# Rotary half-swap moved from SyncE DMAs to ScalarE copies, with its placement in the scalar program and its semaphore counts

A Trainium2 kernel in raw Bass, reviewed for correctness before it was run.

## The reference

~~~python
import jax, jax.numpy as jnp
from jax import lax
import numpy as np
D_MODEL = 1024
BATCH = 1
SEQ = 512
DEPTH = 2
HEAD_DIM = 64
GRID_W = 64
NA_HEADS = 4
NA_WIN_ROWS = 8
NA_WIN_COLS = 16
DIL_HEADS = 6
DIL_PATTERNS = ((128, 1), (512, 4), (2048, 16))
DIL_Q_BLOCK = 128
CONV_CH = 384
CONV_WIDTH = 31
ROPE_THETA = 10000.0
NORM_EPS = 1e-6
NEG_INF = -1e30
NA_W = NA_HEADS * HEAD_DIM
DIL_W = DIL_HEADS * HEAD_DIM
D_MIX = NA_W + DIL_W + CONV_CH
D_IN = 4 * NA_W + 4 * DIL_W + 3 * CONV_CH
kernel_name = "hybrid_na_dilated_conformer_block"
def rms_norm(x, g):
    xf = x.astype(jnp.float32)
    y = xf * lax.rsqrt(jnp.mean(xf * xf, axis=-1, keepdims=True) + NORM_EPS)
    return (y * g.astype(jnp.float32)).astype(x.dtype)
def rotary(x, pos):
    half = HEAD_DIM // 2
    inv_freq = jnp.power(ROPE_THETA, -jnp.arange(half, dtype=jnp.float32) * 2.0 / HEAD_DIM)
    ang = pos.astype(jnp.float32)[:, None] * inv_freq[None, :]
    cos = jnp.cos(ang)[None, :, None, :]
    sin = jnp.sin(ang)[None, :, None, :]
    xf = x.astype(jnp.float32)
    x1, x2 = xf[..., :half], xf[..., half:]
    return jnp.concatenate([x1 * cos - x2 * sin, x2 * cos + x1 * sin], axis=-1).astype(x.dtype)
def neighbourhood_attention(q, k, v, rpb):
    B, S, H, dh = q.shape
    rows = S // GRID_W
    kh = min(NA_WIN_ROWS, rows)
    kw = NA_WIN_COLS
    def to_grid(t):
        return t.reshape(B, rows, GRID_W, H, dh).transpose(1, 0, 3, 2, 4)
    qg, kg, vg = to_grid(q), to_grid(k), to_grid(v)
    cols = np.arange(GRID_W)
    col_start = np.clip(cols - kw // 2, 0, GRID_W - kw)
    col_idx = col_start[:, None] + np.arange(kw)[None, :]
    col_off = col_idx - cols[:, None] + (NA_WIN_COLS - 1)
    bias_cols = rpb[:, :, col_off]
    scale = HEAD_DIM ** -0.5
    def row_step(args):
        q_row, r = args
        r0 = jnp.clip(r - kh // 2, 0, rows - kh)
        k_rows = lax.dynamic_slice_in_dim(kg, r0, kh, axis=0)
        v_rows = lax.dynamic_slice_in_dim(vg, r0, kh, axis=0)
        k_win = k_rows[:, :, :, col_idx]
        v_win = v_rows[:, :, :, col_idx]
        row_off = r0 + jnp.arange(kh) - r + (NA_WIN_ROWS - 1)
        bias = bias_cols[:, row_off].transpose(0, 2, 1, 3)
        s = jnp.einsum('bhcd,ibhcjd->bhcij', q_row, k_win).astype(jnp.float32) * scale
        s = s + bias[None].astype(jnp.float32)
        p = jax.nn.softmax(s.reshape(B, H, GRID_W, kh * kw), axis=-1)
        p = p.reshape(B, H, GRID_W, kh, kw).astype(v.dtype)
        return jnp.einsum('bhcij,ibhcjd->bhcd', p, v_win)
    out = lax.map(row_step, (qg, jnp.arange(rows)))
    return out.transpose(1, 0, 3, 2, 4).reshape(B, S, H * dh)
def dilated_attention(q, k, v):
    B, S, H, dh = q.shape
    nblk = S // DIL_Q_BLOCK
    kt = k.transpose(0, 2, 1, 3)
    vt = v.transpose(0, 2, 1, 3)
    qb = q.transpose(0, 2, 1, 3).reshape(B, H, nblk, DIL_Q_BLOCK, dh).transpose(2, 0, 1, 3, 4)
    offsets = [d * np.arange(-((w // 2) // d), (w // 2) // d + 1) for (w, d) in DIL_PATTERNS]
    scale = HEAD_DIM ** -0.5
    def block_step(args):
        q_blk, start = args
        pos = start + jnp.arange(DIL_Q_BLOCK)
        outs, lses = [], []
        for off in offsets:
            idx = pos[:, None] + off[None, :]
            valid = (idx >= 0) & (idx < S)
            idx_c = jnp.clip(idx, 0, S - 1)
            k_sel = jnp.take(kt, idx_c, axis=2)
            v_sel = jnp.take(vt, idx_c, axis=2)
            s = jnp.einsum('bhqd,bhqnd->bhqn', q_blk, k_sel).astype(jnp.float32) * scale
            s = jnp.where(valid, s, NEG_INF)
            lse = jax.nn.logsumexp(s, axis=-1, keepdims=True)
            p = jnp.exp(s - lse).astype(v.dtype)
            outs.append(jnp.einsum('bhqn,bhqnd->bhqd', p, v_sel).astype(jnp.float32))
            lses.append(lse)
        wts = jax.nn.softmax(jnp.stack(lses, axis=0), axis=0)
        return jnp.sum(wts * jnp.stack(outs, axis=0), axis=0).astype(q.dtype)
    out = lax.map(block_step, (qb, jnp.arange(nblk) * DIL_Q_BLOCK))
    return out.transpose(1, 0, 3, 2, 4).reshape(B, S, H * dh)
def conformer_conv(a, b, w_dw, b_dw, ln_g, ln_b, w_pw, b_pw):
    u = a * jax.nn.sigmoid(b)
    y = lax.conv_general_dilated(
        u, w_dw[:, None, :].astype(u.dtype), window_strides=(1,),
        padding=[(CONV_WIDTH // 2, CONV_WIDTH // 2)],
        dimension_numbers=('NWC', 'WIO', 'NWC'), feature_group_count=CONV_CH) + b_dw
    yf = y.astype(jnp.float32)
    mu = jnp.mean(yf, axis=-1, keepdims=True)
    var = jnp.mean(jnp.square(yf - mu), axis=-1, keepdims=True)
    yn = ((yf - mu) * lax.rsqrt(var + NORM_EPS) * ln_g.astype(jnp.float32) + ln_b.astype(jnp.float32)).astype(u.dtype)
    return jax.nn.silu(yn) @ w_pw + b_pw
def hybrid_layer(x, g, w_in, rpb, w_dw, b_dw, ln_g, ln_b, w_pw, b_pw, w_out, pos):
    B, S, _ = x.shape
    h = rms_norm(x, g)
    z = h @ w_in
    splits = [int(s) for s in np.cumsum([NA_W] * 4 + [DIL_W] * 4 + [CONV_CH] * 2)]
    aq, ak, av, ag, bq, bk, bv, bg, ca, cb, cg = jnp.split(z, splits, axis=-1)
    def heads(t, n):
        return t.reshape(B, S, n, HEAD_DIM)
    ya = neighbourhood_attention(heads(aq, NA_HEADS), heads(ak, NA_HEADS), heads(av, NA_HEADS), rpb)
    ya = ya * jax.nn.silu(ag)
    yb = dilated_attention(rotary(heads(bq, DIL_HEADS), pos), rotary(heads(bk, DIL_HEADS), pos),
                           heads(bv, DIL_HEADS))
    yb = yb * jax.nn.silu(bg)
    yc = conformer_conv(ca, cb, w_dw, b_dw, ln_g, ln_b, w_pw, b_pw) * jax.nn.silu(cg)
    return x + jnp.concatenate([ya, yb, yc], axis=-1) @ w_out
def setup_inputs(seed: int = 0) -> dict:
    key = jax.random.key(seed)
    ks = jax.random.split(key, 13)
    f32 = jnp.float32
    x = jax.random.normal(ks[0], (BATCH, SEQ, D_MODEL), f32)
    norm_g = 1.0 + 0.01 * jax.random.normal(ks[1], (DEPTH, D_MODEL), f32)
    w_in = jax.random.normal(ks[2], (DEPTH, D_MODEL, D_IN), f32) * D_MODEL ** -0.5
    na_rpb = 0.02 * jax.random.normal(ks[3], (DEPTH, NA_HEADS, 2 * NA_WIN_ROWS - 1, 2 * NA_WIN_COLS - 1), f32)
    conv_w = jax.random.normal(ks[4], (DEPTH, CONV_WIDTH, CONV_CH), f32) * CONV_WIDTH ** -0.5
    conv_b = 0.01 * jax.random.normal(ks[5], (DEPTH, CONV_CH), f32)
    conv_ln_g = 1.0 + 0.01 * jax.random.normal(ks[6], (DEPTH, CONV_CH), f32)
    conv_ln_b = 0.01 * jax.random.normal(ks[7], (DEPTH, CONV_CH), f32)
    pw_w = jax.random.normal(ks[8], (DEPTH, CONV_CH, CONV_CH), f32) * CONV_CH ** -0.5
    pw_b = 0.01 * jax.random.normal(ks[9], (DEPTH, CONV_CH), f32)
    w_out = jax.random.normal(ks[10], (DEPTH, D_MIX, D_MODEL), f32) * D_MIX ** -0.5
    final_g = 1.0 + 0.01 * jax.random.normal(ks[11], (D_MODEL,), f32)
    return {"x": x, "norm_g": norm_g, "w_in": w_in, "na_rpb": na_rpb, "conv_w": conv_w,
            "conv_b": conv_b, "conv_ln_g": conv_ln_g, "conv_ln_b": conv_ln_b, "pw_w": pw_w,
            "pw_b": pw_b, "w_out": w_out, "final_g": final_g}
def reference(x, norm_g, w_in, na_rpb, conv_w, conv_b, conv_ln_g, conv_ln_b, pw_w, pw_b, w_out, final_g):
    pos = jnp.arange(x.shape[1])
    h = x
    for l in range(DEPTH):
        h = hybrid_layer(h, norm_g[l], w_in[l], na_rpb[l], conv_w[l], conv_b[l], conv_ln_g[l],
                         conv_ln_b[l], pw_w[l], pw_b[l], w_out[l], pos)
    return rms_norm(h, final_g)
_drawn_inputs = setup_inputs
def setup_inputs(seed=0):
    import zlib
    import numpy as np
    out = dict(_drawn_inputs(seed))
    spreads = {}
    factors = {'norm_g': 8.0,
     'na_rpb': 8.0,
     'conv_b': 8.0,
     'conv_ln_g': 8.0,
     'conv_ln_b': 8.0,
     'pw_b': 8.0,
     'final_g': 5.652}
    for name, (base, spread) in spreads.items():
        noise = np.random.default_rng([zlib.crc32(name.encode()), seed]).standard_normal(out[name].shape)
        drawn = base * np.exp(spread * noise) if base else spread * noise
        out[name] = __import__('jax').numpy.asarray(drawn.astype(out[name].dtype))
    for name, factor in factors.items():
        out[name] = (out[name] * factor).astype(out[name].dtype)
    return out
~~~

## The kernel before

This version passed the check below.

Parts that the change does not touch are left out, as marked.

~~~python
from contextlib import ExitStack
import numpy as np
import concourse.bass as bass
from concourse import mybir
F32 = mybir.dt.float32
F32R = mybir.dt.float32r
ALU = mybir.AluOpType
ACT = mybir.ActivationFunctionType
P = 128
SEQ = 512
D = 1024
DEPTH = 2
GRID_W = 64
ROWS = SEQ // GRID_W
HD = 64
NA_HEADS, DIL_HEADS = 4, 6
WIN_COLS = 16
PATTERNS = ((128, 1), (512, 4), (2048, 16))
CLASSES = PATTERNS[1][1]
REACH = PATTERNS[0][0] // 2
CONV_CH = 384
TAPS = 31
HALO = TAPS // 2
EPS = 1e-6
NEG = -1e30
KD = D // P
CT = CONV_CH // P
QT = SEQ // P
IN_TILES = [("cb", 0), ("bq", 0), ("ca", 0), ("bk", 0), ("cb", 1), ("ca", 1), ("bq", 1), ("cb", 2), ("bk", 1),
# ... lines 30 to 34 left out
PART_AT = {"aq": 0, "ak": 256, "av": 512, "ag": 768, "bq": 1024, "bk": 1408, "bv": 1792, "bg": 2176,
           "ca": 2560, "cb": 2944, "cg": 3328}
N_IN = len(IN_TILES)
PRE = 9
N_CH = N_IN + CT + KD
SPL = 5
RAW = 4
AHEAD = SPL - 2
CAST_AHEAD = SPL - 1
RAW_AHEAD = AHEAD + RAW
# ... lines 45 to 47 left out
PAIRS = 5
DPAIRS = DIL_HEADS // 2
UPP = 8
UNITS = PAIRS * UPP
LAG = 2
PROBS = LAG + 2
SLOTS = UNITS + LAG + 1
DUNITS = DPAIRS * UPP
LOCAL, BATCH = UNITS - DUNITS, 4
Y_OF_PAIR = [2, 3, 4, 0, 1]
K_ORDER = [2, 3, 4, 0, 5, 6, 7, 1]
NAW = 32
NA_LO = [0, 8, 24, 32]
NKEY = ROWS * NAW
BLK = 32
NA_STEP = P // 2
NA_BLOCKS = (SEQ - P) // NA_STEP + 1
PCLS = P // CLASSES
NEAR = 2 * P
DKEY = NEAR + P
NEAR_LO = [min(max(P * b - REACH, 0), SEQ - NEAR) // CLASSES for b in range(QT)]
assert BLK == PCLS and all(d == 1 or d % CLASSES == 0 for _, d in PATTERNS)
BIASES, BIAS_RING, BIAS_AT = UNITS - DUNITS, 6, 14
PREP = 8 + CT * TAPS + 4 * CT
P_G, P_W, P_B = 0, 8, 8 + CT * TAPS
P_LG, P_LB, P_PB = P_B + CT, P_B + 2 * CT, P_B + 3 * CT
TOGETHER = 2
PARTS = [(0, 0, 2), (1, 0, 2), (0, 2, 5), (1, 2, 5), (0, 5, KD), (1, 5, KD), (2, 0, KD // 2), (2, KD // 2, KD)]
FIRST = 3
ON_SCALAR = 1
PARTS_AT = {0: [0], 1: [1], 2: [2, 3], 5: [4, 5], KD: [6, 7]}
X_GROUPS = [(0, 1), (1, 2), (2, 3), (3, 5), (5, 6), (6, 8)]
X_ORDER = [list(range(KD))] + [[2, 3, 4, 0, 5, 6, 1, 7]] * (DEPTH - 1)
WARM = 10
EARLY = RAW_AHEAD
SUMS = [(0, 1, 0), (2, 3, 0), (4, 5, 0), (0, 2, 2), (6, 7, 0), (4, 6, 5), (0, 4, 6)]
COL_HALF, BC_HALF = (5, 2), (6, 3)
X_LATE = 6
W_BEFORE_Y = [1, 2]
LN_SUM, LN_MEAN, LN_COL, LN_BC, LN_SILU = 24, 25, 28, 30, 31
# ... lines 88 to 97 left out
def build(nc, xT, w_in, w_pw, w_out, prm, gfin, nabias, lncnt, rope, out):
    with ExitStack() as ctx:
        def sb(name, shape, dt=F32):
            return ctx.enter_context(nc.sbuf_tensor(name, shape, dt))
        def bank(name):
            return ctx.enter_context(nc.psum_tensor(name, [P, SEQ], F32))
        def sem(name):
            return ctx.enter_context(nc.semaphore(name))
# ... lines 106 to 117 left out
        v_way = nc.dram_tensor("v_way", (DEPTH, PAIRS, BLK, P // BLK, CLASSES * NA_BLOCKS * BLK), F32, kind="Internal").ap()
# ... lines 119 to 221 left out
        MISC_COL, MISC_BC = 0, 1
        MISC_MEAN, MISC_LCOL, MISC_LBC = 2, 3, 4
        MISC_L = 5
        PAIRS_BEFORE = [0, 0, 2, 3, 3]
        USES_BEFORE = [2, 2, 3, 5, 5]
        ROPES = 2 * DPAIRS
        ADD_L = (KD - 1) + 2 * (CT - 1)
        LN_ADDS = KD - 1 + CT - 1
        SQ_L = KD + CT
        STEPS = CT * (TAPS + 1)
# ... lines 232 to 256 left out
        TH_SEQ = [key for _, _, key in sorted(
            [(LN_SILU + 2 * j, 0, ("ln", j)) for j in range(CT)] +
            [(gate_at(c), 1, t) for c, t in enumerate(IN_TILES) if t[0][1] == "g"])]
        TH_L = len(TH_SEQ)
        Y_OF_GATE = {"ag": 0, "bg": 2, "cg": 5}
        def emptied(l, c):
            return ACC0 + N_CH * l + c + 1
        def x_tile(l, k):
# ... lines 265 to 267 left out
        def v_tile(g):
            return IN_TILES.index(("bv", g) if g < DPAIRS else ("av", g - DPAIRS))
        def rope_of(c):
            kind, j = IN_TILES[c]
            return 2 * j + (kind == "bk") if kind in ("bq", "bk") else None
# ... lines 273 to 276 left out
        SUM_AT = {sum_at(c): c for c, t in enumerate(IN_TILES) if t[0] in ("bq", "bk")}
        def tile_at(n):
            return PRE + n // 2, n % 2 == 1
        ROW_BANKS = [tuple(sc), (acc[0], acc[1], tp, misc)]
        ROW_PARTS = [(0, [0]), (0, [1]), (0, [2]), (0, [3]), (1, [0]), (1, [1]), (1, [2, 3])]
        LAST_PAIR = ROW_PARTS[2]
        LAST = DEPTH - 1
        OUT0 = N_IN + CT
        ROOTS = 2 * DEPTH
        QUADS = P // BLK
        V_STORED = 16 * QUADS
# ... lines 288 to 292 left out
        V_STORES = {2: 0, 12: 1, 16: 2, 23: 3, 31: 4}
        V_LOADS = {3: 0, 13: 1, 17: 2, 24: 3, 36: 4}
        X_TILES = [(0, KD // 2), (KD // 2, KD)]
        BY_SP = [QUADS // 2] * (LOCAL // BATCH - 1) + [QUADS - 1]
        P_MOVES = {30 + 4 * q + i: (q, i) for q in range(LOCAL // BATCH) for i in range(QUADS)}
        P_MOVED, P_MOVED_TOO = ([16 * QUADS * n for n in BY_SP], [16 * QUADS * (QUADS - n) for n in BY_SP])
        PV_LOCAL = 39
        X_BLOCKS = {26: 0}
        X_MOVES = {27 + i: (0, i) for i in range(QUADS)}
        X_MOVED = 16 * QUADS * QUADS
# ... lines 303 to 335 left out
        @block.sync
        def _(sp):
            def load(l, c):
                m = nth(l, c) - 1
                if l and c < RAW:
                    sp.wait_ge(tile_done, N_CH * (l - 1) + N_IN + CT + c + 1)
                elif RAW <= m < RAW + FIRST:
                    sp.wait_ge(part_lo, part_with(m - RAW, KD - 1))
                elif m >= RAW + FIRST:
                    sp.wait_ge(lo_ready, m - RAW + 1 - FIRST)
                sp.dma_start(raw[:, m % RAW, :, :], w_in[l, c]).then_inc(raw_in[m % RAW], 16)
            def load_next(l, c):
                f = follows(l, c + RAW_AHEAD)
                if f is not None and by_engines(f[1]):
                    load(*f)
            def load_part(i):
                c, part = part_of(i)
                sp.dma_start(raw[:, c, part, :], w_in[0, c][:, part, :]).then_inc(part_in[i], 16)
            def swap(l, r):
                sp.wait_ge(acc_free, emptied(l, IN_TILES.index(("bk" if r % 2 else "bq", r // 2))))
                for h in range(4):
                    o = 32 * (h ^ 1)
                    sp.dma_start(zsw[32 * h:32 * h + 32, :], zs[o:o + 32, :]).then_inc(swap_in, 16)
            def store_v(l, g):
                sp.wait_ge(v_blocks, PAIRS * l + g + 1)
                for i in range(QUADS):
                    n = v_columns(g)
                    sp.dma_start(v_way[l, g, :, i, 0:n], vB[BLK * i:BLK * (i + 1), 0:n]).then_inc(v_stored, 16)
            def load_v(l, g):
                sp.wait_ge(v_stored, V_STORED * (PAIRS * l + g + 1))
                if PAIRS * l + g >= 2:
                    sp.wait_ge(pv_done, PAIRS * l + max(g - 1, 0))
                for j in range(QUADS):
                    to = v[BLK * j:BLK * (j + 1), g % 2]
                    if g < DPAIRS:
                        t = v_way[l, g].rearrange("p i (r c) -> r p i c", r=CLASSES)[j]
                        sp.dma_start(to[:, :, :], t).then_inc(v_moved[g % 2], 16)
                        t = v_way[l, g].rearrange("p i (r m c) -> m p (i r) c", r=CLASSES, c=BLK)[j]
                        sp.dma_start(v_far[BLK * j:BLK * (j + 1), g % 2].rearrange("p i (r c) -> p (i r) c", r=CLASSES), t)\
                            .then_inc(v_moved[g % 2], 16)
                    else:
                        first = BLK * (j // 2)
                        t = v_way[l, g, :, :, 0:SEQ].rearrange("p i (z c) -> z p i c", z=2)[j % 2]
                        t = t[:, :, first:first + BLK * NA_BLOCKS]
                        sp.dma_start(to[:, :, 0:BLK * NA_BLOCKS], t).then_inc(v_moved[g % 2], 16)
            def move_p(l, q, i):
# ... lines 382 to 386 left out
            def move_x(half, i):
                n = KD // 2 * QT * BLK
                sp.wait_ge(x_blocks, KD // 2 * (half + 1))
                for j in range(QUADS):
                    sp.dma_start(x_turned(half)[BLK * j:BLK * (j + 1), i, :],
                                 ub[BLK * i:BLK * (i + 1), n * j:n * (j + 1)]).then_inc(x_moved, 16)
            def load_bias(l, b):
                m = BIASES * l + b
                if m >= BIAS_RING:
                    used = m - BIAS_RING
                    sp.wait_ge(m_ready, UNITS * (used // BIASES) + DUNITS + used % BIASES + 1)
                sp.dma_start(bias_of(m), nabias[l, b]).then_inc(bias_in[m % BIAS_RING], 16)
            for i, (first, end) in enumerate(X_GROUPS):
                for pt in PARTS_AT.get(first, ()):
                    if pt != ON_SCALAR:
                        load_part(pt)
                sp.dma_start(x[:, first:end, :], xT[:, first:end, :]).then_inc(x_in[i], 16)
            for pt in PARTS_AT[KD]:
                load_part(pt)
            sp.dma_start(cs[:, :, :], rope).then_inc(const_in, 16)
            load(0, 3)
            sp.dma_start(cnt[:, :], lncnt).then_inc(const_in, 16)
            for c in range(RAW, RAW_AHEAD):
                load(0, c)
            for l in range(DEPTH):
                for c in range(PRE):
                    if (r := rope_of(c)) is not None:
                        swap(l, r)
                    load_next(l, c)
                for n in range(UNITS):
                    c, ends = tile_at(n)
                    if ends and (r := rope_of(c)) is not None:
                        swap(l, r)
                    if BIAS_AT <= n < BIAS_AT + BIAS_RING:
                        load_bias(l, n - BIAS_AT)
                    if DUNITS + 2 <= n < DUNITS + 2 + BIASES - BIAS_RING:
                        load_bias(l, n - DUNITS - 2 + BIAS_RING)
                    if n in V_STORES:
                        store_v(l, V_STORES[n])
                    if n in V_LOADS:
                        load_v(l, V_LOADS[n])
                    if l == LAST and n in X_MOVES:
                        move_x(*X_MOVES[n])
                    if n in P_MOVES:
                        move_p(l, *P_MOVES[n])
                for n in range(UNITS, max(P_MOVES) + 1):
                    move_p(l, *P_MOVES[n])
                if l == LAST:
                    sp.wait_ge(tile_done, N_CH * LAST + OUT0 + KD // 2)
                    sp.wait_ge(m_ready, UNITS * DEPTH)
                    for i in range(QUADS):
                        move_x(1, i)
                        if i == 1:
# ... lines 440 to 451 left out
        def _(pe):
            def products(c, a_hi, a_lo, first=0, end=None, order=None, ready=None, used=None):
                slot, to, K = c % SPL, bank_of(c), rows_of(c)
                end = K if end is None else end
# ... lines 456 to 466 left out
            def open_tile(l, c):
# ... lines 468 to 476 left out
                else:
                    pe.wait_ge(acc_free, emptied(l, c - (4 if c in (4, 5) else 2)))
            def in_tile(l, c, first=0, end=KD, ready=None):
                if first == 0:
                    open_tile(l, c)
                elif l == 0 and c < FIRST:
                    pe.wait_ge(part_lo, part_with(c, first))
                products(c, act_hi, act_lo, first, end, order=X_ORDER[l], ready=ready)
            def first_products(i):
# ... lines 486 to 496 left out
            def row_products(half, kps):
                if kps[0] == 0 and half == 0:
                    pe.wait_ge(m_ready, UNITS * DEPTH)
                elif kps[0] == 0:
                    pe.wait_ge(pt_ready, DUNITS * DEPTH)
                    pe.wait_ge(pair_final, PAIRS * DEPTH)
                    pe.wait_ge(acc_free, emptied(LAST, N_IN + 2))
                ks = [2 * kp + kk for kp in kps for kk in range(2)]
                for i, a in ([(i, a) for a in range(QT) for i in ks] if ks[-1] == KD - 1 else
# ... lines 506 to 539 left out
            def scores(l, n):
                g, _, b = unit(n)
                if n % UPP == 0:
                    if g < DPAIRS:
                        pe.wait_ge(qk_ready, ROPES * l + 2 * (g + 1))
                    else:
                        pe.wait_ge(acc_free, emptied(l, IN_TILES.index(("ak", g - DPAIRS))))
                if n:
                    pe.wait_ge(m_ready, UNITS * l + n)
                def product(b, r, h, first, end, keys_of):
                    own, rows = slice(HD * h, HD * (h + 1)), slice(BLK * r, BLK * (r + 1))
                    return nc.tensor.matmul(sc[2 * (b % 2) + h][rows, first:end],
# ... lines 552 to 627 left out
            for l in range(DEPTH):
                if l == 0:
                    pe.wait_ge(acc_free, emptied(0, -2))
                    for i in range(KD):
                        first_products(i)
# ... lines 633 to 682 left out
        def _(act):
            def negate(l, c):
                K = rows_of(c)
                act.wait_ge(whi_in[c % SPL], landed(l, c))
                nc.scalar.activation(w_lo[:, c % SPL, 0:K, :], w_hi[:, c % SPL, 0:K, :].bitcast(F32), ACT.Copy,
                                     scale=-1.0).then_inc(neg_ready, 1)
            def split_hi(l, c):
                m = nth(l, c) - 1
                if N_CH * l + c >= SPL:
                    act.wait_ge(tile_done, N_CH * l + c - SPL + 1)
                act.wait_ge(raw_in[m % RAW], 16 * (m // RAW + (m % RAW >= FIRST)))
                nc.scalar.activation(w_hi[:, c % SPL, :, :], raw[:, m % RAW, :, :], ACT.Copy).then_inc(hi_ready, 1)
            def split_next(l, c):
                f = follows(l, c + AHEAD)
                if f is not None and (f[0] or f[1] >= EARLY):
                    (split_hi if by_engines(f[1]) else negate)(*f)
            def x_there(l, k):
                if l == 0:
                    act.wait_ge(x_in[next(i for i, (first, end) in enumerate(X_GROUPS) if first <= k < end)], 16)
                else:
                    act.wait_ge(acc_free, x_tile(l, k))
            def first_squares(i):
                nc.scalar.activation(y[:, i, :], x[:, X_ORDER[0][i], :], ACT.Square).then_inc(sq_ready, 1)
            def squares(l, i, k):
                x_there(l, k)
                if i >= 2:
                    act.wait_ge(add_done, ADD_L * l + max(1, i - 2))
                nc.scalar.activation(sq[:, i % 2, :], x[:, k, :], ACT.Square)\
                    .then_inc(sq_ready, 1)
            def ln_squares(l, j):
                act.wait_ge(misc_free, MISC_L * l + MISC_MEAN + 1)
                if j >= 2:
                    act.wait_ge(add_done, ADD_L * l + LN_ADDS + 1)
                nc.scalar.activation(sq[:, j % 2, :], y[:, KD - CT + j, :], ACT.Square).then_inc(sq_ready, 1)
            def x_hi(l, i):
                k = X_ORDER[l][i]
                x_there(l, k)
                if l:
                    if i < KD - 1:
                        act.wait_ge(act_used, (KD - 1) * (l - 1) + i + 1)
                    else:
                        act.wait_ge(tile_done, N_CH * l)
                nc.scalar.activation(act_hi[:, k, :], x[:, k, :], ACT.Copy,
                                     scale=par[:, P_G + k:P_G + k + 1]).then_inc(xhi_ready, 1)
            def tanh(l, key, src):
                i = TH_SEQ.index(key)
                act.wait_ge(th_used, TH_L * l + i)
                nc.scalar.activation(th[:, :], src, ACT.Tanh).then_inc(th_ready, 1)
            def exps(l, n):
                act.wait_ge(m_ready, UNITS * l + n + 1)
                nc.scalar.activation(p_of(n), p_of(n), ACT.Exp, scale=-1.0, bias=nmx[:, n % 4:n % 4 + 1],
                                     accum_out=den[:, n % 4:n % 4 + 1]).then_inc(e_ready, 1)
            def norm(l, n):
                act.wait_ge(r_ready, UNITS * l + n + 1)
                nc.scalar.activation(p_of(n), p_of(n), ACT.Copy, scale=rden[:, n % 4:n % 4 + 1]).then_inc(p_ready, 1)
            def empty_turn(l, n):
                g, h, b = unit(n)
                act.wait_ge(t_ready, DUNITS * l + n + 1)
                if n % UPP == 0 and g:
                    act.wait_ge(pv_done, PAIRS * l + g)
                nc.scalar.activation(pT[:, h, 0:DKEY // P, b * P:(b + 1) * P],
                                     tp[:, 0:DKEY].rearrange("p (k t) -> p k t", t=P), ACT.Copy).then_inc(pt_ready, 1)
            def y_hi(l, i):
                k = K_ORDER[i]
                if i == 0:
                    act.wait_ge(tile_done, N_CH * l + N_IN)
                if k >= KD - CT:
                    act.wait_ge(acc_free, emptied(l, N_IN + k - (KD - CT)))
                else:
                    act.wait_ge(pair_final, PAIRS * l + Y_OF_PAIR.index(k) + 1)
                nc.scalar.activation(act_hi[:, k, :], y[:, k, :], ACT.Copy).then_inc(yhi_ready, 1)
            def row_squares(a, half):
                act.wait_ge(row_ready, QT * half + a + 1)
                nc.scalar.activation(y[:, QT * half + a, :], res[:, 2 * a + half, :], ACT.Square,
                                     accum_out=ssum[:, QT * half + a:QT * half + a + 1]).then_inc(row_squared, 1)
            def row_scaled(a):
                act.wait_ge(row_gained, a + 1)
                act.wait_ge(pow_ready, ROOTS + a + 1)
                nc.scalar.activation(res[:, 2 * a, :], res[:, 2 * a, :], ACT.Copy,
                                     scale=rcol[:, a:a + 1]).then_inc(res_act, 1)
            def load_first(to, src, done):
                act.dma_start(to, src).then_inc(done, 16)
            c, part = part_of(ON_SCALAR)
            load_first(par[:, :], prm[0], par_in)
            load_first(raw[:, c, part, :], w_in[0, c][:, part, :], part_in[ON_SCALAR])
            act.wait_ge(consts, 2)
            nc.scalar.activation(th[:, 0:1], ones[:, 0:1], ACT.Copy).then_inc(tables, 1)
            def first_hi(i):
                c, part = part_of(i)
                act.wait_ge(part_in[i], 16)
                nc.scalar.activation(w_hi[:, c, part, :], raw[:, c, part, :], ACT.Copy).then_inc(part_hi, 1)
            for l in range(DEPTH):
                for i in range(KD):
                    for pt in PARTS_AT.get(i, ()) if l == 0 else ():
                        first_hi(pt)
                    if i == 0:
                        act.wait_ge(par_in, 16 * (l + 1))
                    x_hi(l, i)
                if l == 0:
                    for pt in PARTS_AT[KD]:
                        first_hi(pt)
                    for i in range(KD):
                        first_squares(i)
                    for c in range(FIRST, EARLY):
                        split_hi(0, c)
                else:
                    squares(l, KD - 1, KD - 1)
                for c in range(PRE):
                    split_next(l, c)
                    kind, j = IN_TILES[c]
                    if kind == "cb":
                        mid = u[:, j, HALO:HALO + SEQ]
                        act.wait_ge(acc_free, emptied(l, c))
                        nc.scalar.activation(mid, mid, ACT.Tanh).then_inc(cbt_ready, 1)
                for n in range(SLOTS):
                    if LAG < n <= DUNITS + LAG:
                        empty_turn(l, n - LAG - 1)
                    if n < UNITS:
                        exps(l, n)
                    if 0 < n <= UNITS:
                        norm(l, n - 1)
                    if n < UNITS:
                        if n % 2 == 0:
                            split_next(l, tile_at(n)[0])
                    elif n < SLOTS - 1:
                        split_next(l, N_IN + n - UNITS)
                    if n == LN_MEAN + 1:
                        for j in range(CT):
                            ln_squares(l, j)
                    j, phase = divmod(n - LN_SILU, 2)
                    if phase == 0 and 0 < j <= CT:
                        j -= 1
                        act.wait_ge(th_used, TH_L * l + TH_SEQ.index(("ln", j)) + 1)
                        nc.scalar.activation(s_hi[:, j, :], y[:, KD - CT + j, :], ACT.Copy).then_inc(shi_ready, 1)
                    j, phase = divmod(n - LN_SILU, 2)
                    if phase == 0 and 0 <= j < CT:
                        act.wait_ge(hn_ready, CT * (l + 1))
                        tanh(l, ("ln", j), y[:, KD - CT + j, :])
                    if n and n % 2 == 0 and n <= UNITS:
                        c = tile_at(n - 1)[0]
                        kind, j = IN_TILES[c]
                        if kind in Y_OF_GATE:
                            act.wait_ge(acc_free, emptied(l, c))
                            tanh(l, (kind, j), y[:, Y_OF_GATE[kind] + j, :])
                    if n >= UNITS:
                        y_hi(l, n - UNITS)
                for i in range(SLOTS - UNITS, KD):
                    y_hi(l, i)
                    if i == KD - 2:
                        for c in range(N_IN + CT - 1, N_IN + CT + W_BEFORE_Y[l]):
                            split_next(l, c)
                for c in range(N_IN + CT, N_CH):
                    if c >= N_IN + CT + W_BEFORE_Y[l]:
                        split_next(l, c)
                    if c > N_IN + CT and l < LAST:
                        k = c - (N_IN + CT) - 1
                        squares(l + 1, k, k)
            for a in range(QT):
                row_squares(a, 0)
            for a in range(QT):
                row_squares(a, 1)
                if a:
                    row_scaled(a - 1)
            row_scaled(QT - 1)
        @block.gpsimd
        def _(pool):
            def load_hi(l, c):
                src, K = chunk_src(l, c)
                if N_CH * l + c >= SPL:
                    pool.wait_ge(tile_done, N_CH * l + c - SPL + 1)
                pool.dma_start(w_hi[:, c % SPL, 0:K, :], src).then_inc(whi_in[c % SPL], 16)
            def load_lo(l, c):
                src, K = chunk_src(l, c)
                pool.wait_ge(neg_ready, nth(l, c))
                pool.dma_start(w_lo[:, c % SPL, 0:K, :], src, accum_op=ALU.add).then_inc(wlo_in[c % SPL], 16)
            def hi_next(l, c):
                f = follows(l, c + CAST_AHEAD)
                if f is not None and not by_engines(f[1]):
                    load_hi(*f)
            def lo_next(l, c):
                f = follows(l, c + AHEAD)
                if f is not None and not by_engines(f[1]):
                    load_lo(*f)
            def add_squares(l, k, base=0):
                sqs, adds = (SQ_L * l, ADD_L * l) if base == 0 else (SQ_L * l + KD, ADD_L * l + LN_ADDS)
                pool.wait_ge(sq_ready, sqs + k + 1)
                if k >= 2:
                    pool.wait_ge(add_done, adds + k - 1)
                a = sq[:, 0, :] if k == 1 else ssq[:, :]
                nc.gpsimd.tensor_tensor(ssq[:, :], a, sq[:, k % 2, :], ALU.add).then_inc(add_done, 1)
            def root(l, k):
                pool.wait_ge(misc_free, MISC_L * l + k + 1)
                nc.gpsimd.tensor_tensor(rcol[:, :], col[:, :], nhalf[:, :], ALU.pow).then_inc(pow_ready, 1)
            def rotate(l, r):
                pool.wait_ge(swap_in, 64 * (ROPES * l + r + 1))
                nc.gpsimd.tensor_tensor(zsw, zsw, cs[:, 1, :], ALU.mult).then_inc(t2_ready, 1)
            def move_p(l, q, i):
                pool.wait_ge(p_blocks, LOCAL * l + BATCH * (q + 1))
                pool.wait_ge(pv_done, PAIRS * l + DPAIRS)
                for j in range(BY_SP[q], QUADS):
                    pool.dma_start(p_there(q)[BLK * j:BLK * (j + 1), NKEY * i:NKEY * (i + 1)],
                                   p_turned(q)[BLK * i:BLK * (i + 1), NKEY * j:NKEY * (j + 1)]).then_inc(p_moved_too[q], 16)
            nc.gpsimd.memset(ident[:, :], 0.0).then_inc(consts, 1)
            nc.gpsimd.memset(ones[:, :], 1.0).then_inc(consts, 1)
            nc.gpsimd.memset(mean_w[:, :], 1.0 / CONV_CH).then_inc(consts, 1)
            nc.gpsimd.memset(nhalf[:, :], -0.5).then_inc(consts, 1)
            pool.wait_ge(consts, 4)
            nc.gpsimd.affine_select(out=ident[:, :], in_=ident[:, :], compare_op=ALU.not_equal, fill=1.0, base=0,
                                    pattern=[[-1, P]], channel_multiplier=1).then_inc(consts, 1)
            for l in range(DEPTH):
                if l == 0:
                    pool.wait_ge(const_in, 32)
                else:
                    add_squares(l, KD - 1)
# ... lines 897 to 902 left out
                for n in range(UNITS + 1):
# ... lines 904 to 909 left out
                    if n == LN_SUM:
                        pool.wait_ge(conv_step, STEPS * (l + 1))
                        for j in range(1, CT):
                            a = y[:, KD - CT, :] if j == 1 else ssq[:, :]
                            nc.gpsimd.tensor_tensor(ssq[:, :], a, y[:, KD - CT + j, :], ALU.add).then_inc(add_done, 1)
                            pool.wait_ge(add_done, ADD_L * l + KD - 1 + j)
                    if n == LN_MEAN + 1:
                        for j in range(1, CT):
# ... lines 918 to 932 left out
            for a in range(QT):
                pool.wait_ge(row_col, a + 1)
                nc.gpsimd.tensor_tensor(rcol[:, a:a + 1], col[:, a:a + 1], nhalf[:, a:a + 1], ALU.pow)\
                    .then_inc(pow_ready, 1)
        @block.vector
        def _(dve):
            own = [0]
            def step(ins):
                own[0] += 1
                ins.then_inc(dve_own, 1)
                dve.wait_ge(dve_own, own[0])
            def column(l, k, width):
# ... lines 945 to 964 left out
            def empty_tile(l, c):
                kind, j = IN_TILES[c]
                dve.wait_ge(tile_done, N_CH * l + c + 1)
                if kind == "cb":
                    scaled(u[:, j, HALO:HALO + SEQ], c, 0.5).then_inc(acc_free, 1)
                elif kind == "ca":
                    half = y[:, KD - CT + j, :]
                    scaled(half, c, 0.5).then_inc(acc_free, 1)
                    dve.wait_ge(acc_free, emptied(l, c))
                    dve.wait_ge(cbt_ready, CT * l + j + 1)
                    mid = u[:, j, HALO:HALO + SEQ]
                    nc.vector.scalar_tensor_tensor(out=mid, in0=mid, scalar=1.0, in1=half, op0=ALU.add,
                                                   op1=ALU.mult).then_inc(u_ready, 1)
                elif kind in ("bq", "bk"):
                    scaled_by_class(zs, c, HD ** -0.5 if kind == "bq" else 1.0).then_inc(acc_free, 1)
                    dve.wait_ge(acc_free, emptied(l, c))
                    is_k = kind == "bk"
                    if j or l:
                        dve.wait_ge(qk_ready, ROPES * l + 2 * j - 1 + is_k)
                    nc.vector.tensor_tensor(zc[:, int(is_k), :], zs, cs[:, 0, :], ALU.mult).then_inc(dve_own, 1)
                    own[0] += 1
                elif kind in ("bv", "av"):
                    g = j if kind == "bv" else DPAIRS + j
                    if PAIRS * l + g:
                        dve.wait_ge(v_blocks, PAIRS * l + g)
                    (scaled_by_class if kind == "bv" else scaled_by_column)(vT, c, 1.0).then_inc(acc_free, 1)
                    dve.wait_ge(acc_free, emptied(l, c))
                    before = PAIRS * l + g
                    if before:
# ... lines 994 to 1002 left out
                elif kind == "aq":
                    def by_block(a):
                        return a.rearrange("p (r b c) -> p r b c", b=QT, r=ROWS)
                    ins = nc.vector.tensor_tensor(queries[:, (DPAIRS + j) % 2, :].rearrange("p (b r c) -> p r b c", b=QT, r=ROWS),
                                                  by_block(bank_of(c)[:, :]), by_block(rstd[:, :]), ALU.mult)
                    ins.then_inc(acc_free, 1)
                elif kind == "ak":
                    scaled_by_column(keys[:, (DPAIRS + j) % 2, :], c, HD ** -0.5).then_inc(acc_free, 1)
                else:
                    scaled(y[:, Y_OF_GATE[kind] + j, :], c, 0.5).then_inc(acc_free, 1)
            def rotated(l, r):
                dve.wait_ge(t2_ready, ROPES * l + r + 1)
                dve.wait_ge(dve_own, own[0])
                z = zc[:, r % 2, :]
                if r % 2:
                    ins = nc.vector.tensor_tensor(keys[:, r // 2 % 2, :], z, zsw, ALU.add)
                else:
# ... lines 1020 to 1022 left out
                    ins = nc.vector.tensor_tensor(to, by_tile(z), by_tile(zsw), ALU.add)
                ins.then_inc(qk_ready, 1)
            def turn_blocks(half):
                if half == 0:
# ... lines 1027 to 1030 left out
                for k in range(*X_TILES[half]):
                    nc.vector.transpose(to[:, k - X_TILES[half][0]], x[:, k, :].rearrange("p (a j t) -> p a j t", a=QT, t=BLK))\
                        .then_inc(x_blocks, 1)
            def conv_taps(l, first, count):
                for i in range(first, min(first + count, STEPS)):
                    j, t = divmod(i, TAPS + 1)
# ... lines 1037 to 1050 left out
                    else:
                        a = y[:, KD - CT + j, :]
                        ins = nc.vector.tensor_tensor(a, a, acc2[:, :], ALU.add)
                    ins.then_inc(conv_step, 1)
            def maxima(l, n):
                g, h, b = unit(n)
# ... lines 1057 to 1070 left out
            def turn_p(l, n):
# ... lines 1072 to 1077 left out
                to = p_turned(q).rearrange("p (j u h t) -> p u h j t", j=QUADS, u=BATCH, t=BLK)[:, u]
                nc.vector.transpose(to, p_of(n).rearrange("p (h j t) -> p h j t", j=QUADS, t=BLK)).then_inc(p_blocks, 1)
            def reciprocal(l, n):
                dve.wait_ge(e_ready, UNITS * l + n + 1)
                nc.vector.reciprocal(rden[:, n % 4:n % 4 + 1], den[:, n % 4:n % 4 + 1]).then_inc(r_ready, 1)
            def silu(l, key, t):
                dve.wait_ge(th_ready, TH_L * l + TH_SEQ.index(key) + 1)
                nc.vector.scalar_tensor_tensor(out=t, in0=th[:, :], scalar=1.0, in1=t, op0=ALU.add,
                                               op1=ALU.mult).then_inc(th_used, 1)
            def gated(l, g):
                dve.wait_ge(pv_done, PAIRS * l + g + 1)
                gate = ("bg", g) if g < DPAIRS else ("ag", g - DPAIRS)
                dve.wait_ge(th_used, TH_L * l + TH_SEQ.index(gate) + 1)
                t = y[:, Y_OF_PAIR[g], :]
                if g < DPAIRS:
# ... lines 1093 to 1095 left out
                else:
                    t = t.rearrange("p (r b c) -> p r b c", b=QT, r=ROWS)
                    o = ob[:, :].rearrange("p (b r c) -> p r b c", b=QT, r=ROWS)
                    ins = nc.vector.tensor_tensor(t, o, t, ALU.mult)
                ins.then_inc(pair_final, 1)
            def pointwise(l, j):
                dve.wait_ge(tile_done, N_CH * l + N_IN + j + 1)
                dve.wait_ge(th_used, TH_L * l + TH_SEQ.index(("cg", j)) + 1)
                t = y[:, KD - CT + j, :]
                nc.vector.scalar_tensor_tensor(out=t, in0=acc[(N_IN + j) % 2][:, :],
                                               scalar=par[:, P_PB + j:P_PB + j + 1], in1=t, op0=ALU.add,
                                               op1=ALU.mult).then_inc(acc_free, 1)
            def y_lo(l, i):
                k = K_ORDER[i]
# ... lines 1110 to 1112 left out
            def add_product(l, k):
                c = N_IN + CT + k
                dve.wait_ge(tile_done, N_CH * l + c + 1)
                nc.vector.tensor_tensor(x[:, k, :], x[:, k, :], bank_of(c)[:, :], ALU.add).then_inc(acc_free, 1)
            def add_squares(l, i):
                dve.wait_ge(sq_ready, SQ_L * l + i + 1)
                if i >= 2:
                    dve.wait_ge(add_done, ADD_L * l + i - 1)
                nc.vector.tensor_tensor(ssq[:, :], sq[:, 0, :] if i == 1 else ssq[:, :], sq[:, i % 2, :],
                                        ALU.add).then_inc(add_done, 1)
            def weights_lo(l, c, first, end):
                m = nth(l, c) - 1
                return nc.vector.tensor_tensor(w_lo[:, c % SPL, first:end, :], raw[:, m % RAW, first:end, :],
# ... lines 1126 to 1149 left out
            dve.wait_ge(cleared, 1)
            nc.vector.memset(nmx[:, :], 0.0).then_inc(acc_free, ACC0)
            for l in range(DEPTH):
                for i in range(KD):
# ... lines 1154 to 1311 left out
def rope_table():
# ... lines 1313 to 1315 left out
    out = np.stack([np.tile(cos, (4, 1)), np.concatenate([-sin, sin, -sin, sin])], 1)
    out = out.reshape(P, 2, SEQ // CLASSES, CLASSES).transpose(0, 1, 3, 2).reshape(P, 2, SEQ)
    return np.ascontiguousarray(out.astype(np.float32))
def na_bias(rpb):
# ... lines 1320 to 1330 left out
    L = rpb.shape[0]
    full = full.reshape(L, NA_HEADS // 2, 2, QT, P, NKEY).transpose(0, 1, 3, 2, 4, 5)
    return np.ascontiguousarray(full.reshape(L, 2 * UPP, P, NKEY))
def kernel(x, norm_g, w_in, na_rpb, conv_w, conv_b, conv_ln_g, conv_ln_b, pw_w, pw_b, w_out, final_g):
# ... lines 1335 to 1355 left out
    aps = [nc.dram_tensor(k, a.shape, mybir.dt.from_np(a.dtype), kind="ExternalInput").ap() for k, a in arrays.items()]
    aps.append(nc.dram_tensor("out", (QT, P, D), F32, kind="ExternalOutput").ap())
# ... lines 1358 to 1361 left out
~~~

## The change

Rotary embedding needs each 32-partition half of a head exchanged with its partner. The earlier version did this with four SBUF-to-SBUF DMAs per tile on the SyncE queue. The new version makes the exchange with four ScalarE copies from `zs` to `zsw`, which avoids the fixed DMA latency and frees the SyncE queue for loads. During the score units the four copies are spread over two consecutive units so that `exps` and `norm` are not held up for long, and `swap_in` now rises by one per complete swap.

~~~diff
--- before.py
+++ after.py
@@ -350,13 +350,8 @@
                     load(*f)
             def load_part(i):
                 c, part = part_of(i)
                 sp.dma_start(raw[:, c, part, :], w_in[0, c][:, part, :]).then_inc(part_in[i], 16)
-            def swap(l, r):
-                sp.wait_ge(acc_free, emptied(l, IN_TILES.index(("bk" if r % 2 else "bq", r // 2))))
-                for h in range(4):
-                    o = 32 * (h ^ 1)
-                    sp.dma_start(zsw[32 * h:32 * h + 32, :], zs[o:o + 32, :]).then_inc(swap_in, 16)
             def store_v(l, g):
                 sp.wait_ge(v_blocks, PAIRS * l + g + 1)
                 for i in range(QUADS):
                     n = v_columns(g)
@@ -409,15 +404,10 @@
             for c in range(RAW, RAW_AHEAD):
                 load(0, c)
             for l in range(DEPTH):
                 for c in range(PRE):
-                    if (r := rope_of(c)) is not None:
-                        swap(l, r)
                     load_next(l, c)
                 for n in range(UNITS):
-                    c, ends = tile_at(n)
-                    if ends and (r := rope_of(c)) is not None:
-                        swap(l, r)
                     if BIAS_AT <= n < BIAS_AT + BIAS_RING:
                         load_bias(l, n - BIAS_AT)
                     if DUNITS + 2 <= n < DUNITS + 2 + BIASES - BIAS_RING:
                         load_bias(l, n - DUNITS - 2 + BIAS_RING)
@@ -731,8 +721,16 @@
             def exps(l, n):
                 act.wait_ge(m_ready, UNITS * l + n + 1)
                 nc.scalar.activation(p_of(n), p_of(n), ACT.Exp, scale=-1.0, bias=nmx[:, n % 4:n % 4 + 1],
                                      accum_out=den[:, n % 4:n % 4 + 1]).then_inc(e_ready, 1)
+            def swap(l, r, first=0, end=QUADS):
+                if first == 0:
+                    act.wait_ge(acc_free, emptied(l, IN_TILES.index(("bk" if r % 2 else "bq", r // 2))))
+                for h in range(first, end):
+                    o = BLK * (h ^ 1)
+                    ins = nc.scalar.activation(zsw[BLK * h:BLK * (h + 1), :], zs[o:o + BLK, :], ACT.Copy)
+                if end == QUADS:
+                    ins.then_inc(swap_in, 1)
             def norm(l, n):
                 act.wait_ge(r_ready, UNITS * l + n + 1)
                 nc.scalar.activation(p_of(n), p_of(n), ACT.Copy, scale=rden[:, n % 4:n % 4 + 1]).then_inc(p_ready, 1)
             def empty_turn(l, n):
@@ -793,8 +791,10 @@
                     if kind == "cb":
                         mid = u[:, j, HALO:HALO + SEQ]
                         act.wait_ge(acc_free, emptied(l, c))
                         nc.scalar.activation(mid, mid, ACT.Tanh).then_inc(cbt_ready, 1)
+                    if (r := rope_of(c)) is not None:
+                        swap(l, r)
                 for n in range(SLOTS):
                     if LAG < n <= DUNITS + LAG:
                         empty_turn(l, n - LAG - 1)
                     if n < UNITS:
@@ -823,8 +823,10 @@
                         kind, j = IN_TILES[c]
                         if kind in Y_OF_GATE:
                             act.wait_ge(acc_free, emptied(l, c))
                             tanh(l, (kind, j), y[:, Y_OF_GATE[kind] + j, :])
+                    if 0 < n < UNITS and (r := rope_of(tile_at(n - 1 - n % 2)[0])) is not None:
+                        swap(l, r, *((QUADS // 2, QUADS) if n % 2 else (0, QUADS // 2)))
                     if n >= UNITS:
                         y_hi(l, n - UNITS)
                 for i in range(SLOTS - UNITS, KD):
                     y_hi(l, i)
@@ -873,9 +875,9 @@
             def root(l, k):
                 pool.wait_ge(misc_free, MISC_L * l + k + 1)
                 nc.gpsimd.tensor_tensor(rcol[:, :], col[:, :], nhalf[:, :], ALU.pow).then_inc(pow_ready, 1)
             def rotate(l, r):
-                pool.wait_ge(swap_in, 64 * (ROPES * l + r + 1))
+                pool.wait_ge(swap_in, ROPES * l + r + 1)
                 nc.gpsimd.tensor_tensor(zsw, zsw, cs[:, 1, :], ALU.mult).then_inc(t2_ready, 1)
             def move_p(l, q, i):
                 pool.wait_ge(p_blocks, LOCAL * l + BATCH * (q + 1))
                 pool.wait_ge(pv_done, PAIRS * l + DPAIRS)
~~~

## The check

The check is the build for the chip, then a run in the instruction-level simulator with its race detector on. The run must end, and the outputs must be finite and agree with the reference within bounds. The ways it can end:

A. it passes
B. a data race: two accesses to the same memory (SBUF, PSUM or DRAM) that nothing orders, a PSUM bank conflict among them
C. a semaphore race: a wait that different increments can meet, or an increment or clear that is not ordered with a wait and can change what the wait sees
D. deadlock or hang: instructions wait on each other for ever, whether the build finds the cycle, the simulator stops, or the run times out
E. NaN or inf turns up in an output or on the way
F. wrong values: finite, but they differ from the reference by more than the check allows
G. a read of memory that was never written or still holds another tile's data, or an access out of bounds
H. the build refuses the kernel: no space, an operand or instruction that the hardware rules do not allow, or a check of the builder such as low-precision accumulation
I. the chip stops the program with an error

## The review, before the run

**Operands.** Each copy covers 32 partitions and starts on a multiple of 32. `o = BLK * (h ^ 1)` gives 32, 0, 96, 64, the same exchange as before. Input and output are the same shapes the DMAs used, and `ACT.Copy` without a scale keeps the value. Safe.

**Order of one full swap.** `act.wait_ge(acc_free, emptied(...))` orders the copies after the DVE write of `zs`. Only the fourth copy increments `swap_in`. ScalarE is a strict FIFO according to the Trainium skill's page on TensorE, so that one increment should cover the earlier three. DVE overwrites `zs` only after `rotated` of the previous rope tile. That call waits on `t2_ready`, and so on the swap. Safe when there is exactly one swap per tile.

**Deadlock.** In the PRE loop `swap` follows `split_next(l, c)`, so the weights for tile c + 3 are already split when ScalarE blocks on `emptied(l, c)`. The "cb" branch already blocks the same way. In the unit loop the wait stands where gate tiles already wait, at an even n for the tile that ended at n - 1. No cycle found.

**SyncE.** The removed waits did not protect the remaining visible transfers: `load`, `store_v`, `load_v` and later ring loads have waits of their own. The first bias loads rely on fresh space that is not shown; this is a small doubt.

**Counts on `swap_in`.** `rotate` waits for `ROPES * l + r + 1` with ROPES = 6, so exactly six increments per layer are required. In PRE, tiles 1, 3, 6 and 8 are bq0, bk0, bq1 and bk1, which gives r = 0, 1, 2, 3 and four increments. In the unit loop, bq2 and bk2 should give two more.

The unit loop chooses its tile with `rope_of(tile_at(n - 1 - n % 2)[0])` under `0 < n < UNITS`. For n = 2m and n = 2m + 1 with m ≥ 1, both give tile PRE + m - 1, as intended. For n = 1 the argument is 1 - 1 - 1 = -1. `tile_at(-1)` is `PRE + (-1) // 2` = 9 - 1 = 8, and `IN_TILES[8]` is `("bk", 1)`, so r = 3. The guard excludes n = 0 but not n = 1.

At n = 1 ScalarE therefore runs `swap(l, 3, 2, 4)`. Because `first` is 2 it takes no wait on `acc_free`. It rewrites `zsw[64:128]` from `zs` and increments `swap_in` again. The PRE loop had already done the complete swap of that tile.

**Consequences.**
- The extra copies may meet `rotate(l, 3)` on Pool, which multiplies `zsw` in place, and `rotated(l, 3)` on DVE, which reads it. `swap` itself orders nothing here. The preceding `exps(l, 1)` waits on `m_ready`, and whether that covers `rotated(l, 3)` depends on DVE lines not shown.
- In layer 0 the fifth increment is this stray one. `rotate(0, 4)` waits for 5 and is released before bq2 has been swapped. The real swap of bq2 writes `zsw` after `acc_free`, and nothing makes it wait for Pool's early multiply, or makes Pool wait for it. Those are unordered accesses to the same bytes.
- `rotate(0, 5)` waits for 6, which the swap of bq2 meets, so it too runs ahead of bk2.
- Layer 0 ends at 7, exactly what `rotate(1, 0)` waits for, so that call no longer depends on layer 1's first swap.

All increments come from ScalarE in program order, so which one meets each wait is fixed. This is not two producers competing for a wait. The extra increment only loosens waits, so it does not hang. Values would be wrong as well, because a swapped tile could miss its sine multiply, but the race detector should object to `zsw` first. All the bytes involved were written earlier, so NaN is unlikely.

The least trustworthy place is the unit-loop condition at n = 1, together with the `swap_in` count in `rotate`.

Chances: A 3%, B 83%, C 4%, D 1%, E 1%, F 6%, G 1%, H 1%, I 0%.

Forecast: B.

## The result

The version failed with a data race.

~~~text
RaceCondition: Single-core race (core 0)
READ(sq) without proper synchronization with prior op WRITE(sq) which is Activation instruction #60, but this READ is only synchronized with Activation instructions through #57.
Prior Instruction I-4003 : ACT Activation out=[dt.float32@sq_set+66048:[[1024, 32], [1, 512]]] in=[dt.float32@sq_set+98304:[[1024, 32], [1, 512]], 0, 1, 0] func=ActivationFunctionType.Copy 
Current Instruction I-4849 :  PL TensorTensor wait:S[swap_in]>=4 out=[dt.float32@sq_set+512:[[1024, 128], [1, 512]]] in=[dt.float32@sq_set+512:[[1024, 128], [1, 512]], dt.float32@cs_set+512:[[1024, 128], [1, 512]]] op=AluOpType.mult  update:S[t2_ready]++1
~~~

## The repair

A later version passed the same check. Against the failing version:

~~~diff
--- before.py
+++ after.py
@@ -721,21 +721,19 @@
             def exps(l, n):
                 act.wait_ge(m_ready, UNITS * l + n + 1)
                 nc.scalar.activation(p_of(n), p_of(n), ACT.Exp, scale=-1.0, bias=nmx[:, n % 4:n % 4 + 1],
                                      accum_out=den[:, n % 4:n % 4 + 1]).then_inc(e_ready, 1)
             def swap(l, r, first=0, end=QUADS):
                 if first == 0:
                     act.wait_ge(acc_free, emptied(l, IN_TILES.index(("bk" if r % 2 else "bq", r // 2))))
                 for h in range(first, end):
                     o = BLK * (h ^ 1)
-                    ins = nc.scalar.activation(zsw[BLK * h:BLK * (h + 1), :], zs[o:o + BLK, :], ACT.Copy)
-                if end == QUADS:
-                    ins.then_inc(swap_in, 1)
+                    nc.scalar.activation(zsw[BLK * h:BLK * (h + 1), :], zs[o:o + BLK, :], ACT.Copy).then_inc(swap_in, 1)
             def norm(l, n):
                 act.wait_ge(r_ready, UNITS * l + n + 1)
                 nc.scalar.activation(p_of(n), p_of(n), ACT.Copy, scale=rden[:, n % 4:n % 4 + 1]).then_inc(p_ready, 1)
             def empty_turn(l, n):
                 g, h, b = unit(n)
                 act.wait_ge(t_ready, DUNITS * l + n + 1)
                 if n % UPP == 0 and g:
                     act.wait_ge(pv_done, PAIRS * l + g)
                 nc.scalar.activation(pT[:, h, 0:DKEY // P, b * P:(b + 1) * P],
@@ -818,19 +816,19 @@
                     if phase == 0 and 0 <= j < CT:
                         act.wait_ge(hn_ready, CT * (l + 1))
                         tanh(l, ("ln", j), y[:, KD - CT + j, :])
                     if n and n % 2 == 0 and n <= UNITS:
                         c = tile_at(n - 1)[0]
                         kind, j = IN_TILES[c]
                         if kind in Y_OF_GATE:
                             act.wait_ge(acc_free, emptied(l, c))
                             tanh(l, (kind, j), y[:, Y_OF_GATE[kind] + j, :])
-                    if 0 < n < UNITS and (r := rope_of(tile_at(n - 1 - n % 2)[0])) is not None:
+                    if 1 < n < UNITS and (r := rope_of(tile_at(n - 1 - n % 2)[0])) is not None:
                         swap(l, r, *((QUADS // 2, QUADS) if n % 2 else (0, QUADS // 2)))
                     if n >= UNITS:
                         y_hi(l, n - UNITS)
                 for i in range(SLOTS - UNITS, KD):
                     y_hi(l, i)
                     if i == KD - 2:
                         for c in range(N_IN + CT - 1, N_IN + CT + W_BEFORE_Y[l]):
                             split_next(l, c)
                 for c in range(N_IN + CT, N_CH):
@@ -870,19 +868,19 @@
                 pool.wait_ge(sq_ready, sqs + k + 1)
                 if k >= 2:
                     pool.wait_ge(add_done, adds + k - 1)
                 a = sq[:, 0, :] if k == 1 else ssq[:, :]
                 nc.gpsimd.tensor_tensor(ssq[:, :], a, sq[:, k % 2, :], ALU.add).then_inc(add_done, 1)
             def root(l, k):
                 pool.wait_ge(misc_free, MISC_L * l + k + 1)
                 nc.gpsimd.tensor_tensor(rcol[:, :], col[:, :], nhalf[:, :], ALU.pow).then_inc(pow_ready, 1)
             def rotate(l, r):
-                pool.wait_ge(swap_in, ROPES * l + r + 1)
+                pool.wait_ge(swap_in, QUADS * (ROPES * l + r + 1))
                 nc.gpsimd.tensor_tensor(zsw, zsw, cs[:, 1, :], ALU.mult).then_inc(t2_ready, 1)
             def move_p(l, q, i):
                 pool.wait_ge(p_blocks, LOCAL * l + BATCH * (q + 1))
                 pool.wait_ge(pv_done, PAIRS * l + DPAIRS)
                 for j in range(BY_SP[q], QUADS):
                     pool.dma_start(p_there(q)[BLK * j:BLK * (j + 1), NKEY * i:NKEY * (i + 1)],
                                    p_turned(q)[BLK * i:BLK * (i + 1), NKEY * j:NKEY * (j + 1)]).then_inc(p_moved_too[q], 16)
             nc.gpsimd.memset(ident[:, :], 0.0).then_inc(consts, 1)
             nc.gpsimd.memset(ones[:, :], 1.0).then_inc(consts, 1)
~~~

## Which parts matter

Each of these was run through the same check:

- only the part of the repair at lines 730 to 732 (from `ins = nc.scalar.activation(zsw[BLK * h:BLK * (h + 1), :], zs[o:o + BLK`) of the failing version: failed with a data race, as before
- only the part of the repair at lines 827 to 827 (from `if 0 < n < UNITS and (r := rope_of(tile_at(n - 1 - n % 2)[0])) is not `) of the failing version: passed the check
- only the part of the repair at lines 879 to 879 (from `pool.wait_ge(swap_in, ROPES * l + r + 1)`) of the failing version: deadlocked ("DeadlockException: Deadlock detected! / simulate(): machine quiescent with 46 timeline(s) still parked — deadlock: /   core 0 I-3965: parked on SemWait { wait: SyncWait { sync_type: semaphore, id: 152, ant_name: Some("acc_free"), wait_mode: sem_ge_imm, wait_value: Some(46), wait_reg: None }, receive_overhead_ns: 8 }")

## Why

**Cause.** The failing lines are in ScalarE's unit loop: `if 0 < n < UNITS and (r := rope_of(tile_at(n - 1 - n % 2)[0])) is not None:` followed by `swap(l, r, *((QUADS // 2, QUADS) if n % 2 else (0, QUADS // 2)))`.

The guard admits n = 1. There the argument is 1 - 1 - 1 = -1, and `tile_at(-1)` returns `PRE + n // 2` = 9 - 1 = 8. `IN_TILES[8]` is `("bk", 1)`, so r = 2·1 + 1 = 3. That tile was already swapped in full at c = 8 of the PRE loop. At n = 1 ScalarE therefore runs `swap(l, 3, 2, 4)` a second time. Since `first` is 2, the wait on `acc_free` is skipped.

**From there to the message.** The reader waits for `swap_in` ≥ 4. `ROPES * l + r + 1` equals 4 only for l = 0, r = 3, so it is `rotate(0, 3)`, which reads all 128 partitions of `zsw`. The PRE swaps r = 0, 1, 2, 3 supply the four increments it needs. The stray copies come later in ScalarE's program and no wait of this call covers them.

The write in the message starts at 66048 = 64·1024 + 512, which is partition 64. Its input starts at 98304 = 96·1024, which is partition 96. That is the h = 2 copy, `zsw[64:96]` from `zs[96:128]`, the first copy of the stray half.

The instruction number agrees under one assumption. Layer 0 issues on ScalarE:
- 1 table copy, 8 `x_hi`, 8 `first_hi`, 8 `first_squares` and 4 `split_hi`: 29;
- in PRE, 5 splits, 3 tanh and 16 copies: 53;
- `exps`, `split_next`, `exps`, `norm` up to the stray: 57.

The stray h = 2 copy is then the 58th activation, or #60 if the two `load_first` DMAs are counted. The lines shown do not state the numbering. On this count the last PRE copy is #55 and #57 is the `split_next` activation in unit 0. The lines shown do not settle which wait brings Pool up to #57.

**The repair.** `1 < n < UNITS` removes the stray half swap. Run alone, this part passed, so it is the cure and not a silencing of the check. It also brings `swap_in` back to six increments per layer. That pass also shows that one increment on the last copy was enough for the checker.

The other two parts belong together and have nothing to do with this fault. They count every copy, and `rotate` multiplies by `QUADS` to match.
- The copy part alone raced again. Its message is not shown: the unrepaired guard leaves the stray copies in, and with four increments per swap the old wait of 1 for `rotate(0, 0)` is also met after a single copy.
- The `rotate` part alone deadlocked. With the guard unrepaired, ScalarE gives 7 increments per layer, 14 in all, while `rotate(0, 3)` then needs 16. The stop can come earlier: in ScalarE's program the swap of bq0 precedes the swap of bk0, and Pool's `rotate(0, 0)` already needs 4 increments where the first swap gives one.

**Not settled.** The engine of the parked I-3965 is not named, and DVE's and Pool's calling order is left out. The later consequences of the seventh increment, such as `rotate(0, 4)` being released early, follow from the arithmetic, but no run reports them.

## On a chip

Harm is possible on a chip: ScalarE and Pool run independently, and the Trainium skill's architecture overview calls unsynchronised concurrent access to the same memory a real hazard. While `zs` still holds bk1, a stray copy that lands before the multiply rewrites the same values, but one that lands during or after it can replace products in `zsw[64:128]` with unmultiplied ones, which does harm if `rotated(0, 3)` has not yet read them, and the extra increment also lets the `swap_in` waits of later `rotate` calls be met too soon. This rests on the code and that page; no chip run is shown.

## The review in hindsight

The review was right in both cause and letter. The deciding step was to evaluate the new index at the first odd trip: "For n = 1 the argument is 1 - 1 - 1 = -1", then `tile_at(-1)` = 8 and r = 3, a tile the PRE loop had already swapped.

Of the consequences it listed, the first is the one the tool reported: the stray copies meeting `rotate(l, 3)` on Pool. It left open whether the `m_ready` wait in `exps(l, 1)` closes that pair. The tool answered that Pool's read is not ordered with the copy.

Its view that the single increment on the fourth copy covers the earlier three held up, because the guard-only run kept that increment and passed. The doubt about the waits removed from SyncE came to nothing in the same run. The early release of `rotate(0, 4)` and `rotate(0, 5)` is sound arithmetic, but no run shown reports it.

## What to carry to other kernels

When work is split over two trips of a loop and the tile is found by an index such as `n - 1 - n % 2`, evaluate that index at the first trips the guard admits: Python floor division turns -1 into the previous, valid tile instead of failing. Then count the increments per layer against the largest wait; one too many loosens every later wait by one step. A change in how often a semaphore rises must be made on the incrementing and the waiting side together: either side alone failed here, one with a race and the other with a deadlock, though both runs kept the unrepaired guard, so the race may have been the stray copies again; the deadlock follows from the counts.
